# A change to a kernel

A Trainium2 kernel in raw Bass. Each change is traced through the code before it is run; then its result is given, and at the end why.

## The inputs

From the reference program:

~~~python
D_MODEL = 1024
BATCH = 1
SEQ = 256
DEPTH = 2
CHUNK = 64
MEM_LEN = 256
Q_BLOCK = 128
N_MIXERS = 2
DA_HEADS = 6
DA_HEAD_DIM = 64
DA_WIDTH = DA_HEADS * 2 * DA_HEAD_DIM
HG_HEADS = 6
HG_KEY_DIM = 128
HG_VAL_DIM = 128
HG_KEY_WIDTH = HG_HEADS * HG_KEY_DIM
HG_VAL_WIDTH = HG_HEADS * HG_VAL_DIM
MEM_HEADS = 4
MEM_HEAD_DIM = 64
MEM_WIDTH = MEM_HEADS * MEM_HEAD_DIM
MIX_WIDTH = DA_WIDTH + MEM_WIDTH
D_FF_DENSE = 2816
N_EXPERTS = 8
TOP_K = 2
D_FF_EXPERT = 3584
EPS = 1e-6
MASK_VALUE = -1e30
N_A = (DEPTH + 1) // 2
N_B = DEPTH // 2
F32 = jnp.float32
HEAD_DIM = 64
N_ATTN_HEADS = 8
N_KV_GROUPS = 2
GQA_RATIO = N_ATTN_HEADS // N_KV_GROUPS
ATTN_WIDTH = N_ATTN_HEADS * HEAD_DIM
N_MLP_GROUPS = 8
MLP_WIDTH = N_MLP_GROUPS * HEAD_DIM
MIX_WIDTH_2 = ATTN_WIDTH + MLP_WIDTH
KV_WIDTH = N_KV_GROUPS * HEAD_DIM
N_BRANCH = 3
GATE_WIDTH = N_ATTN_HEADS * N_BRANCH
IN_SIZES = [ATTN_WIDTH] + [KV_WIDTH] * 6 + [GATE_WIDTH, MLP_WIDTH, MLP_WIDTH]
ROT_DIM = HEAD_DIM // 4
def setup_inputs(seed=0):
    out = dict(first_inputs(seed))
    for name, value in second_inputs(seed + 1).items():
        if name != "x":
            out[name + "_2"] = value
    return out
def setup_inputs(seed=0):
    import zlib
    import numpy as np
    out = dict(_drawn_inputs(seed))
    spreads = {}
    factors = {'a_lam_q2': 2.778,
     'a_subln': 4.889,
     'a_mem_norm': 8.0,
     'b_norm_mix': 3.702,
     'b_out_norm': 7.601,
     'b_mem_norm': 8.0,
     'dense_norm': 3.977,
     'cmp_b1_2': 3.639,
     'gmlp_ln_g_2': 4.85,
     'gmlp_ln_b_2': 22.62,
     'ple_norm_g_2': 7.289,
     'moe_norm': 8.0}
    for name, (base, spread) in spreads.items():
        noise = np.random.default_rng([zlib.crc32(name.encode()), seed]).standard_normal(out[name].shape)
        drawn = base * np.exp(spread * noise) if base else spread * noise
        out[name] = __import__('jax').numpy.asarray(drawn.astype(out[name].dtype))
    for name, factor in factors.items():
        out[name] = (out[name] * factor).astype(out[name].dtype)
    return out
~~~

## The kernel

This version passes the check below. Parts that the changes do not touch are left out, as marked.

~~~python
import numpy as np
import concourse.bass as bass
from concourse import mybir
from concourse.alu_op_type import AluOpType as ALU
F32 = mybir.dt.float32
F32R = mybir.dt.float32r
I32 = mybir.dt.int32
U8 = mybir.dt.uint8
U32 = mybir.dt.uint32
ACT = mybir.ActivationFunctionType
AX_X = mybir.AxisListType.X
P = 128
S = 256
TT = S // P
D = 1024
KT = D // P
EPS = 1e-6
NEG = -1e30
FAR = 1e32
HEADS = 6
MEM_HEADS = 4
HD = 64
CH = 64
LAM_INIT = 0.8 - 0.6 * float(np.exp(-0.3 * 0))
SLOPES = [float(np.float32(2.0 ** (-8.0 * (h + 1) / HEADS))) for h in range(HEADS)]
FF = 2816
FE = 3584
NE = 8
TURN = 4
POOL_SHARE = 768
CAP = P
NH2 = 8
GROUPS = 2
NC = 15
CSTR = 16
PAIRS = 16
GW = 24
ETILES = FE // P
DENSE_AT = NE * ETILES
FFCOLS = 2 * D + D
SLOT = FFCOLS + 8
class Line:
    alone = None
    def __init__(self, nc, name, eng=None, step=1):
        self.nc, self.eng, self.step = nc, eng, step
        self.sem = nc.alloc_semaphore(name)
        self.reset()
    def reset(self):
        self.count, self.terms, self.seen = 0, (), {}
    def wait(self, *marks):
        for line, value, terms in marks:
            key = (line, terms)
            if self.seen.get(key, 0) >= value:
                continue
            self.seen[key] = value
            for loop, per_turn in terms:
                value = loop.index * per_turn + value
            self.eng.wait_ge(line.sem, value)
            if self.alone is not None and terms:
                self.eng.sem_inc(self.alone, 1)
    def mark(self, inst):
        inst.then_inc(self.sem, self.step)
        self.count += self.step
        return (self, self.count, self.terms)
    def __call__(self, marks, fn, *args, **kw):
        self.wait(*marks)
        return self.mark(fn(*args, **kw))
    def now(self):
        return (self, self.count, self.terms)
    def at(self, n):
        return (self, self.count + n * self.step, self.terms)
class Turns:
    met = None
    def __init__(self, nc, n, lines, per):
        self.nc, self.n, self.lines, self.per = nc, n, lines, per
        self.fori = nc.Fori(0, n)
    def __enter__(self):
        if any(q.terms for q in self.lines):
            for q in {q.eng: q for q in self.lines if q.eng is not None}.values():
                q.eng.sem_inc(self.met, 1)
        i = self.index = self.fori.__enter__()
        self.start = {q: q.count for q in self.lines}
        for q in self.lines:
            k = self.per.get(q, 0)
            q.terms += ((self, k),) if k else ()
            q.seen = {}
        return i
    def __exit__(self, *exc):
        for q in self.lines:
            k = self.per.get(q, 0)
            if exc[0] is None:
                assert q.count - self.start[q] == k, (q.sem.name, q.count - self.start[q], k)
            q.count = self.start[q] + self.n * k
            q.terms = q.terms[:-1] if k else q.terms
            q.seen = {}
        return self.fori.__exit__(*exc)
def before(mark):
    line, value, terms = mark
    assert value - terms[-1][1] > 0, (line.sem.name, value, terms)
    return (line, value - terms[-1][1], terms)
class Bank:
    def __init__(self, ap):
        self.ap, self.free = ap, ()
class Ring:
    def __init__(self, nc, sp, W, lines, split):
        self.nc, self.sp, self.W, self.lines, self.split = nc, sp, W, lines, split
        self.reset()
    def reset(self, slot_free=(), parts_free=()):
        self.free = [slot_free] * len(self.lines)
        self.parts_free = [parts_free] * 2
        self.sources, self.arrival, self.ready = [], {}, {}
        self.loaded = self.released = self.taken = 0
    def plan(self, sources, raw=False):
        self.sources += [(s, raw) for s in sources]
        self._fill()
    def _fill(self):
        n = len(self.lines)
        while self.loaded < len(self.sources) and self.loaded < self.released + n:
            k = self.loaded % n
            src = self.sources[self.loaded][0]
            self.sp.wait(*self.free[k])
            self.arrival[self.loaded] = self.lines[k].mark(
                self.nc.sync.dma_start(self.W[:, k, 0:src.shape[-1]], src))
            self.loaded += 1
    def _split(self, c):
        if c < len(self.sources) and not self.sources[c][1] and c not in self.ready:
            k = c % len(self.lines)
            width = self.sources[c][0].shape[-1]
            parity = c % 2
            made, read = self.split(self.W[:, k, :], width, parity, (self.arrival[c],), self.parts_free[parity])
            self.free[k] = read
            self.ready[c] = (parity, made)
            self.released = c + 1
            self._fill()
    def take(self):
        c = self.taken
        self._split(c)
        self.taken += 1
        return self.ready[c]
    def taken_by(self, mark):
        self.parts_free[(self.taken - 1) % 2] = (mark,)
        self._split(self.taken)
    def take_raw(self):
        c = self.taken
        self.taken += 1
        return self.W[:, c % len(self.lines), :], self.arrival[c]
    def taken_raw_by(self, mark):
        self.free[(self.taken - 1) % len(self.lines)] = (mark,)
        self.released = self.taken
        self._fill()
        self._split(self.taken)
def program(nc, dr, out):
    vec, act_e, pe_e, pool_e, sync = nc.vector, nc.scalar, nc.tensor, nc.gpsimd, nc.sync
    V = Line(nc, "vector_done", vec)
    A = Line(nc, "scalar_done", act_e)
    T = Line(nc, "tensor_done", pe_e)
    G = Line(nc, "gpsimd_done", pool_e)
    SP = Line(nc, "sync_done", sync)
    Turns.met = nc.alloc_semaphore("loop_entered")
    SP.alone = Turns.met
    AS = Line(nc, "high_part_split", act_e)
    VS = Line(nc, "low_part_split", vec)
    GS = Line(nc, "low_part_split_gpsimd", pool_e)
    TF = Line(nc, "ff_tensor_done", pe_e)
    VF = Line(nc, "ff_vector_done", vec)
    AF = Line(nc, "ff_scalar_done", act_e)
    VG = Line(nc, "gather_vector_done", vec)
    slots = [Line(nc, f"slot{k}_loaded", step=16) for k in range(TURN)]
    const_in = Line(nc, "constants_loaded", step=16)
    SEEDED = (TF, VF, AF, AS, VS, GS)
    mem_in = Line(nc, "memory_loaded", step=16)
    layer_in = Line(nc, "layer_loaded", step=16)
    stored = Line(nc, "result_stored", step=16)
    lines = [V, A, T, G, SP, AS, VS, GS, TF, VF, AF, VG, *slots, const_in, mem_in, layer_in]
    def seed():
        for q in SEEDED:
            q.eng.sem_inc(q.sem, 64)
            q.count += 64
    seed()
    def sb(name, shape, dt=F32):
        return nc.alloc_sbuf_tensor(name, shape, dt)
    X = sb("residual", [P, TT, D])
    HT = sb("hidden_columns", [P, KT, S])
    XN = sb("normalised_rows", [P, TT, D])
    HH = sb("hidden_columns_high", [P, KT, S], F32R)
    HL = sb("hidden_columns_low", [P, KT, S], F32R)
    KVB = sb("memory_keys_values_b", [P, 4, S])
    WH = sb("weights_high", [P, 2, 2 * D], F32R)
    WL = sb("weights_low", [P, 2, 2 * D], F32R)
    DH = sb("down_weights_high", [P, 2, D], F32R)
    DL = sb("down_weights_low", [P, 2, D], F32R)
    W = sb("weight_ring", [P, TURN, SLOT])
    AH = sb("gated_columns_high", [P, 2, S], F32R)
    AL = sb("gated_columns_low", [P, 2, S], F32R)
    GC = sb("gated_columns", [P, 2, S])
    SG = sb("silu_columns", [P, 2, S])
    IDENT = sb("identity", [P, P])
    DIST = sb("distance", [P, 384])
    CAUS = sb("causal", [P, 384])
    LEVEL = sb("level_masks", [P, 8, P], U8)
    RESET = sb("chunk_reset", [P, S])
    TRIL = sb("keep_lower", [P, P])
    ROPE = sb("rope", [P, TT, 16])
    CROPE = sb("rope_compressed", [NC, 16])
    CMPA = sb("compressed_mask_add", [P, TT, NC])
    CMPK = sb("compressed_mask_keep", [P, TT, NC])
    IOTA = sb("expert_numbers", [P, NE])
    PLACE = sb("place_numbers", [P, CAP])
    ONES = sb("ones", [P, P])
    GAINS = sb("gains", [P, 7, KT])
    SMALL = sb("small_parameters", [P, 10])
    LBL = sb("bound_logits", [P, HEADS])
    ROUT = sb("router", [P, KT, NE])
    FING = sb("row_gain", [P, D])
    ST = sb("statistics", [P, 160])
    STI = sb("indices", [P, 16], U32)
    ARENA = sb("arena", [P, 11264])
    PS = nc.alloc_psum_tensor("banks", [P, 8, 512], F32)
    banks = [Bank(PS[:, b, :]) for b in range(8)]
    def f32(ap):
        return ap.bitcast(F32)
    def split_part(raw, high, low, n, share, arrived, free):
        AS.wait(*arrived)
        VS.wait(*arrived)
        h = AS(free, act_e.copy, high[:, 0:n], raw[:, 0:n])
        v = VS((h, *free), vec.tensor_tensor, low[:, 0:n - share], raw[:, 0:n - share], f32(high[:, 0:n - share]),
               ALU.subtract)
        if not share:
            return (h, v)
        GS.wait(*arrived)
        g = GS((h, *free), pool_e.tensor_tensor, low[:, n - share:n], raw[:, n - share:n],
               f32(high[:, n - share:n]), ALU.subtract)
        return (h, v, g)
    def split_chunk(raw, width, parity, arrived, free):
        made = split_part(raw, WH[:, parity, :], WL[:, parity, :], width, 0, arrived, free)
        return made, made
    ring = Ring(nc, SP, W, slots, split_chunk)
    def product(to, lh, ll, rh, rl, first, last):
        pe_e.matmul(to, lh, rh, start=first, stop=False)
        pe_e.matmul(to, lh, rl, start=False, stop=False)
        return pe_e.matmul(to, ll, rh, start=False, stop=last)
    used = [0]
    def room(*shape):
        n = int(np.prod(shape))
        a, used[0] = used[0], used[0] + n
        assert used[0] <= 11264, used[0]
        ap = ARENA[:, a:a + n]
        if len(shape) == 2:
            ap = ap.rearrange("p (a b) -> p a b", a=shape[0])
        if len(shape) == 3:
            ap = ap.rearrange("p (a b c) -> p a b c", a=shape[0], b=shape[1])
        return ap
    stat_used = [0]
    def stat(n=1):
        if stat_used[0] + n > 160:
            stat_used[0] = 0
        a = stat_used[0]
        stat_used[0] += n
        return ST[:, a:a + n]
    def spread(ap, n):
        return ap.unsqueeze(2).broadcast_to([ap.shape[0], ap.shape[1], n])
    def root(ssq, n, width, ready):
        m = V(ready, vec.tensor_scalar, ssq, ssq, 1.0 / width, EPS, ALU.mult, ALU.add)
        m = A((m,), act_e.activation, ssq, ssq, ACT.Sqrt)
        return V((m,), vec.reciprocal, ssq, ssq)
    def turn(src, n, gain, dst, ready, free=()):
        marks, k = [], 0
# ... lines 268 to 289 left out
        return tuple(marks[-8:])
    def rms_scale(src, dst, width, ready, free=()):
        ssq = stat(TT)
        marks = []
        for t in range(TT):
            marks.append(A((*ready, *free), act_e.activation, dst[:, t, :], src[:, t, :], ACT.Square,
                           accum_out=ssq[:, t:t + 1]))
        r = root(ssq, TT, width, tuple(marks))
        return tuple(A((r,), act_e.activation, dst[:, t, :], src[:, t, :], ACT.Copy, scale=ssq[:, t:t + 1])
                     for t in range(TT))
    def norm_columns(src, gain, dst, ready, free=()):
        m = rms_scale(src, XN, D, ready, (T.now(), V.now()))
        return turn(lambda t, c: XN[:, t, c * P:(c + 1) * P], KT, gain, dst, m, free)
    bank_turn = [0]
    def next_bank():
        bank_turn[0] += 1
        return banks[4 + bank_turn[0] % 4]
# ... lines 307 to 326 left out
    def copy_to(dst, scale=1.0, func=ACT.Copy):
        def go(c, seen, m):
            return (A((m,), act_e.activation, dst[:, 2 * c:2 * c + 2, :], seen, func, scale=scale),)
        return go
    def copy_rows(dst, scale=1.0, func=ACT.Copy):
        def go(c, seen, m):
            return (A((m,), act_e.activation, dst[:, :, c * 256:(c + 1) * 256], seen, func, scale=scale),)
        return go
    def add_rows(dst):
        def go(c, seen, m):
            part = dst[:, :, c * 256:(c + 1) * 256]
            return (V((m,), vec.tensor_tensor, part, part, seen, ALU.add),)
        return go
    TRI = [(0, P, 0), (1, S, P)]
    FULL = [(0, S, 0), (1, S, S)]
    def attend(heads, segs, q_of, k_of, v_of, prepare, finish, ready, bufs, vw, keys=P, keep=None, maps=1):
        ncol = max(c + n for _, n, c in segs)
        P_, PT = bufs
        state = {}
        def scores(h):
            got = []
            for m in range(maps):
                bank = banks[(h * maps + m) % 4]
                T.wait(*ready, *bank.free)
                for q, n, c in segs:
                    last = pe_e.matmul(bank.ap[:, c:c + n], q_of(h, m, q), k_of(h, m, n), start=True, stop=True)
                got.append((bank, T.mark(last)))
            state[h] = got
# ... lines 355 to 443 left out
    KVA = room(4, S)
    MT = room(KT, S)
    LEVEL4 = room(8, P).bitcast(I32)
    for dst, name in ((X, "x"), (IDENT, "ident"), (DIST, "dist"), (CAUS, "causal"), (LEVEL4, "levels"),
                      (RESET, "reset"), (TRIL, "tri"), (ROPE, "rope"), (CROPE, "crope"), (CMPA, "cmp_add"),
                      (CMPK, "cmp_keep"), (IOTA, "iota"), (PLACE, "place"), (GAINS, "gains"), (SMALL, "small"), (LBL, "b_lb_logits"),
                      (ROUT, "moe_router")):
        const_in.mark(act_e.dma_start(dst if name == "levels" else dst[:], dr[name]))
    consts = const_in.now()
    mem_in.mark(act_e.dma_start(XN[:], dr["mem"]))
    ring.plan([dr[w][c] for w in ("a_w_mem_kv", "b_w_mem_kv") for c in range(2)]
              + [dr["a_w_in"][c] for c in range(10)] + [dr["a_w_out"][c] for c in range(4)])
    ones = V((), vec.memset, ONES[:, :], 1.0)
    for q in (V, A, T, G):
        q.wait(consts)
    V((), vec.tensor_copy, LEVEL[:, :, :], LEVEL4)
    g_amix, g_amem, g_bmix, g_bmem, g_dense, g_moe = (GAINS[:, i, :] for i in range(6))
    LAM = sb("lambda", [P, 1])[:, :]
    prod = stat(2)
# ... lines 463 to 471 left out
    GA = sb("gain_a", [P, KT])[:, :]
    GB = sb("gain_b", [P, KT])[:, :]
# ... lines 474 to 477 left out
    LB = sb("bound", [P, HEADS])[:, :]
    OMLB = sb("one_less_bound", [P, HEADS])[:, :]
# ... lines 480 to 484 left out
    lb_ready = V((m,), vec.tensor_scalar, OMLB, LB, -1.0, 1.0, ALU.mult, ALU.add)
    m = tuple(A((mem_in.now(),), act_e.activation, HT[:, 4 * t:4 * t + 4, :].rearrange("p a b -> p (a b)"),
                XN[:, t, :], ACT.Square, accum_out=ST[:, 150 + t:151 + t]) for t in range(TT))
    r = root(ST[:, 150:152], TT, D, m)
# ... lines 489 to 500 left out
    def mixer_memory(kv, qm, O, ready, bufs):
        kT, v = kv[:, 0:2, :], kv[:, 2:4, :]
        def rows_of(h):
            return slice(64 * (h % 2), 64 * (h % 2) + 64)
        def finish(h, seen, tot, m):
            return V((m,), vec.tensor_tensor, O[:, :, 768 + h * HD:768 + (h + 1) * HD], seen, spread(tot, HD),
                     ALU.mult)
        return attend(MEM_HEADS, FULL, lambda h, m, q: qm[rows_of(h), h // 2, q * P:(q + 1) * P],
                      lambda h, m, n: kT[rows_of(h), h // 2, 0:n], lambda h, i: v[:, i, h * HD:(h + 1) * HD],
                      None, finish, (*memory_kv, *ready), bufs, HD)
    def head_norm(O, ready):
        heads = O[:, :, 0:768]
        ssq = stat(TT * HEADS)
        for t in range(TT):
            sq = A(ready, act_e.activation, XN[:, t, 0:768], heads[:, t, :], ACT.Square)
        sq = V((sq,), vec.tensor_reduce, ssq.rearrange("p (t h) -> p t h", t=TT),
               XN[:, :, 0:768].rearrange("p t (h e) -> p t h e", h=HEADS), AX_X, ALU.add)
        r = root(ssq, 12, P, (sq,))
        for t in range(TT):
            part = heads[:, t, :].rearrange("p (h e) -> p h e", h=HEADS)
            r2 = V((r,), vec.tensor_tensor, part, part, spread(ssq[:, t * HEADS:(t + 1) * HEADS], P), ALU.mult)
        return r2
# ... lines 523 to 525 left out
    O = room(TT, D)
# ... lines 527 to 531 left out
    def half(m):
        return slice(64 * m, 64 * m + 64)
    def with_distance(h, mine, raw, ready):
        return V(ready, vec.scalar_tensor_tensor, mine, DIST[:, :], -SLOPES[h], raw, ALU.mult, ALU.add)
    def diff_out(h, seen, tot, m):
        return A((m,), act_e.copy, O[:, :, h * P:(h + 1) * P], seen)
# ... lines 538 to 545 left out
    def start_anew():
        nc.all_engine_barrier()
        for q in lines:
            pool_e.sem_clear(q.sem)
            q.reset()
        nc.all_engine_barrier()
        ring.reset()
        for b in banks:
            b.free = ()
        seed()
    class Swiglu:
        vector_ops, scalar_ops = 3, 1
        def __call__(self, ff, j, gate, up, made):
            w, b = ff.width, j % 2
            a = AF((made, ff.tile_done(j - 2)), act_e.activation, SG[:, b, 0:w], gate, ACT.Silu)
            return self.parts(ff, j, a, SG[:, b, 0:w], up, ())
        def parts(self, ff, j, a, one, other, ready):
            w, b = ff.width, j % 2
            v = VF((a, *ready, ff.tile_done(j - 2)), vec.tensor_tensor, GC[:, b, 0:w], one, other, ALU.mult)
            v = VF((v, ff.down_done(j - 2)), vec.tensor_copy, AH[:, b, 0:w], GC[:, b, 0:w])
            return VF((v,), vec.tensor_tensor, AL[:, b, 0:w], GC[:, b, 0:w], f32(AH[:, b, 0:w]), ALU.subtract)
    class Conv(Swiglu):
        vector_ops, scalar_ops = 9, 1
        def __call__(self, ff, j, gate, up, made):
            c = W[:, j % TURN, FFCOLS:FFCOLS + 8]
            VF.wait(made, ff.tile_done(j - 1))
            done = []
            for i, src in enumerate((gate, up)):
                k, buf = c[:, 4 * i:4 * i + 4], CV[:, i, :]
                v = VF((), vec.tensor_scalar, buf, src, k[:, 2:3], k[:, 3:4], ALU.mult, ALU.add)
                v = VF((v,), vec.scalar_tensor_tensor, buf[:, 1:S], src[:, 0:S - 1], k[:, 1:2], buf[:, 1:S],
                       ALU.mult, ALU.add)
                done.append(VF((v,), vec.scalar_tensor_tensor, buf[:, 2:S], src[:, 0:S - 2], k[:, 0:1],
                               buf[:, 2:S], ALU.mult, ALU.add))
            a = AF((done[0], ff.tile_done(j - 2)), act_e.activation, SG[:, j % 2, :], CV[:, 0, :], ACT.Silu)
            return self.parts(ff, j, a, SG[:, j % 2, :], CV[:, 1, :], (done[1],))
    class Chunks:
        def __init__(self, ap, first, width=FFCOLS):
            self.ap, self.first, self.width = ap, first, width
        def __call__(self, n):
            at = self.first + n
            if isinstance(at, int):
                return self.ap[at]
            return self.ap[bass.ds(at, 1)].rearrange("o p n -> (o p) n")
    def fold_rows(dst):
        def go(m):
            for t in range(TT):
                VF((m,), vec.tensor_tensor, dst[:, t, :], dst[:, t, :],
                   PS[:, 2 * t:2 * t + 2, :].rearrange("p a b -> p (a b)"), ALU.add)
        go.ops = TT
        return go
    class FeedForward:
        def __init__(self, chunks, width, gate_tile, fold):
            self.chunks, self.width, self.gate_tile, self.fold = chunks, width, gate_tile, fold
            v = gate_tile.vector_ops
            self.per = {TF: 2 * TURN, VF: v * TURN + fold.ops, AF: gate_tile.scalar_ops * TURN,
                        VS: 2 * TURN, AS: 2 * TURN, GS: TURN, **{q: 16 for q in slots}}
            self.places = {"gate_up": (TF, lambda j: 2 * j if j else 1),
                           "down": (TF, lambda j: 2 * j + 3 if j < TURN - 1 else 2 * TURN),
                           "tile": (VF, lambda j: v * (j + 1)),
                           "split_down": (VS, lambda j: 2 * j + 2),
                           "split_gate_up_gpsimd": (GS, lambda j: j if j else TURN)}
        def at(self, kind, j):
            if j >= 0:
                return self.marks[kind, j]
            line, place = self.places[kind]
            return (line, self.start[line] - self.per[line] + place(j + TURN), line.terms)
        def tile_done(self, j):
            return self.at("tile", j)
        def down_done(self, j):
            return self.at("down", j)
        def begin(self, first=0):
            SP.wait(*[m for marks in ring.free for m in marks])
            self.load(0, first)
            for q in (VS, AS, GS):
                q.wait(*ring.parts_free[0], *ring.parts_free[1])
            self.split_gate_up(0, slots[0].now(), ())
        def load(self, j, tile):
            slots[j % TURN].mark(sync.dma_start(W[:, j % TURN, 0:self.chunks.width], self.chunks(tile)))
        def split_gate_up(self, j, arrived, free):
            return split_part(W[:, j % TURN, 0:2 * D], WH[:, j % 2, :], WL[:, j % 2, :], 2 * D, POOL_SHARE,
                              (arrived,), free)
        def split_down(self, j, free):
            return split_part(W[:, j % TURN, 2 * D:3 * D], DH[:, j % 2, :], DL[:, j % 2, :], D, 0, (), free)[1]
        def tiles(self, n, first, more):
            self.n, self.marks = n, {}
            self.start = {q: q.count for q in (TF, VF, VS, GS)}
            split = {0: (VS.now(), GS.now())}
            for j in range(n):
                if j + 1 < n or more:
                    tile = first + j + 1
                    if not isinstance(tile, int):
                        tile = sync.snap(tile)
                    SP.wait(self.at("split_down", j + 1 - TURN),
                            self.at("split_gate_up_gpsimd", j + 1 - TURN) if j + 1 < TURN else split[0][1],
                            self.tile_done(j + 1 - TURN))
                    self.load(j + 1, tile)
                    split[j + 1] = self.split_gate_up(j + 1, slots[(j + 1) % TURN].now(),
                                                      (self.at("gate_up", j - 1),))
                    self.marks["split_gate_up_gpsimd", j + 1] = split[j + 1][-1]
                self.marks["split_down", j] = self.split_down(j, (self.down_done(j - 2),))
                self.gate_up(j, split[j])
                if j:
                    self.down(j - 1)
            self.down(n - 1)
            self.fold(TF.now())
        def gate_up(self, j, split):
            w = self.width
            bank = banks[4 + j % 2]
            wh, wl = (x[:, j % 2, :].rearrange("p (k n) -> p k n", k=KT) for x in (WH, WL))
            TF.wait(*split, self.tile_done(j - 2))
            for h in range(2):
                for i in range(KT):
                    last = product(bank.ap[:, h * 256:h * 256 + w], wh[:, i, h * P:(h + 1) * P],
                                   wl[:, i, h * P:(h + 1) * P], HH[:, i, 0:w], HL[:, i, 0:w], i == 0, i == KT - 1)
            made = self.marks["gate_up", j] = TF.mark(last)
            self.marks["tile", j] = self.gate_tile(self, j, bank.ap[:, 0:w], bank.ap[:, 256:256 + w], made)
        def down(self, j):
            TF.wait(self.at("split_down", j), self.tile_done(j))
            if j == 0:
                TF.wait((VF, self.start[VF], VF.terms))
            for t in range(self.width // P):
                cut = slice(t * P, (t + 1) * P)
                for h in range(2):
                    cols = slice(h * 512, (h + 1) * 512)
                    last = product(banks[2 * t + h].ap, AH[:, j % 2, cut], AL[:, j % 2, cut], DH[:, j % 2, cols],
                                   DL[:, j % 2, cols], j == 0, j == self.n - 1)
            self.marks["down", j] = TF.mark(last)
        def turns(self, n, first=0):
            with Turns(nc, n, lines, self.per) as i:
                self.tiles(TURN, first + i * TURN, True)
        def run(self, tiles, ready):
            TF.wait(*ready)
            VF.wait(*ready)
            for b in banks:
                TF.wait(*b.free)
            self.turns(tiles // TURN)
            if tiles % TURN:
                self.tiles(tiles % TURN, tiles // TURN * TURN, False)
            return self.end()
        def end(self):
            done = TF.now(), VF.now(), AF.now(), VS.now(), AS.now(), GS.now()
            for b in banks:
                b.free = done
            ring.reset((VS.now(), GS.now(), VF.now()), (TF.now(),))
            return done
    class GatheredFeedForward(FeedForward):
        def __init__(self, chunks, fold):
            super().__init__(chunks, CAP, Swiglu(), fold)
            self.per.update({TF: 3 * TURN, VF: 2 * TURN + fold.ops, AF: 2 * TURN})
            n = TURN
            self.places.update({
                "gate_up": (TF, lambda j: (1, 2)[j] if j < 2 else 3 * j - 2),
                "turned": (TF, lambda j: 3 if j == 0 else 3 * j + 2 if j < n - 1 else 3 * n - 2),
                "down": (TF, lambda j: 3 * j + 6 if j < n - 2 else 3 * n - (n - 1 - j)),
                "multiplied": (VF, lambda j: 2 * j if j else 1),
                "tile": (VF, lambda j: 2 * j + 3 if j < n - 1 else 2 * n),
                "split_down": (VS, lambda j: 2 * j + 3 if j < n - 1 else 2 * n)})
        def tiles(self, n, first, more):
            self.n, self.marks = n, {}
            self.start = {q: q.count for q in (TF, VF, VS, GS)}
            split = {0: (VS.now(), GS.now())}
            for j in range(n):
                tile = sync.snap(first + j + 1)
                SP.wait(self.at("split_down", j + 1 - TURN),
                        self.at("split_gate_up_gpsimd", j + 1 - TURN) if j + 1 < TURN else split[0][1])
                self.load(j + 1, tile)
                split[j + 1] = self.split_gate_up(j + 1, slots[(j + 1) % TURN].now(), (self.at("gate_up", j - 1),))
                self.marks["split_gate_up_gpsimd", j + 1] = split[j + 1][-1]
                if j:
                    self.marks["split_down", j - 1] = self.split_down(j - 1, (self.down_done(j - 3),))
                self.gate_up(j, split[j])
                if j:
                    self.turn_tile(j - 1)
                if j > 1:
                    self.down(j - 2)
            self.marks["split_down", n - 1] = self.split_down(n - 1, (self.down_done(n - 3),))
            self.turn_tile(n - 1)
            self.down(n - 2)
            self.down(n - 1)
            for (kind, j), mark in self.marks.items():
                if kind in self.places and kind != "split_gate_up_gpsimd":
                    line, place = self.places[kind]
                    assert mark[1] == self.start[line] + place(j), (kind, j)
            self.fold(TF.now())
        def gate_up(self, j, split):
            bank, b = banks[4 + j % 2], j % 2
            wh, wl = (x[:, b, :].rearrange("p (k n) -> p k n", k=KT) for x in (WH, WL))
            TF.wait(*split, self.tile_done(j - 2))
            for i in range(KT):
                last = product(bank.ap[:, 0:2 * P], HH[:, i, 0:CAP], HL[:, i, 0:CAP], wh[:, i, :], wl[:, i, :],
                               i == 0, i == KT - 1)
            made = self.marks["gate_up", j] = TF.mark(last)
            a = AF((made, self.at("multiplied", j - 2)), act_e.activation, SG[:, b, 0:P], bank.ap[:, 0:P], ACT.Silu)
            self.marks["multiplied", j] = VF((a, self.at("turned", j - 2)), vec.tensor_tensor, GC[:, b, 0:P],
                                             SG[:, b, 0:P], bank.ap[:, P:2 * P], ALU.mult)
        def turn_tile(self, j):
            b = j % 2
            to = banks[4 + b].ap[:, 2 * P:3 * P]
            turned = self.marks["turned", j] = TF((self.at("multiplied", j),), pe_e.transpose, to, GC[:, b, 0:P],
                                                  IDENT[:, :])
            h = AF((turned, self.down_done(j - 2)), act_e.copy, AH[:, b, 0:CAP], to)
            self.marks["tile", j] = VF((h,), vec.tensor_tensor, AL[:, b, 0:CAP], to, f32(AH[:, b, 0:CAP]),
                                       ALU.subtract)
# ... lines 750 to 758 left out
    QK = HT[:, 0:HEADS, :]
    AIN = room(HEADS, TT, P)
    ACR = FING[:, 0:HEADS * P].rearrange("p (h n) -> p h n", h=HEADS)
    O = XN
    mq = project(3, h_ready, copy_to(qT), "columns")
    def forget(c, seen, m):
        a = A((m,), act_e.activation, F_[:, 2 * c:2 * c + 2, :], seen, ACT.Sigmoid)
        b = A((m,), act_e.activation, kT[:, 2 * c:2 * c + 2, :], seen, ACT.Sigmoid, scale=-1.0)
        return (b,)
# ... lines 768 to 802 left out
        def cut(ap):
            return ap.rearrange("p h (b s n) -> p (h b) s n", s=2, n=n)
# ... lines 805 to 819 left out
    def chunk(ap, c):
        return ap[:, :, c * CH:(c + 1) * CH]
    def wide(ap):
        return ap.broadcast_to([P, HEADS, CH])
# ... lines 824 to 841 left out
        bank.free = (A((mc,), act_e.copy, ACR[:, h0:h0 + w, :],
                       bank.ap[:, 0:w * P].rearrange("p (h n) -> p h n", h=w)),)
# ... lines 844 to 858 left out
    SQ = QK.rearrange("p h n -> p (h n)").rearrange("p (t n) -> p t n", t=TT)
# ... lines 860 to 877 left out
    PICK, PICKT, YA, HE = room(TT, CAP), room(TT, P), room(D), room(KT, CAP)
    SEL, RANK, COMB = room(TT, NE + 1), room(TT, NE + 1), room(TT, NE + 1)
    SHIFT = room(TT)
    COUNT = sb("expert_counts", [P, NE + 1], I32)
    def fold_expert(m):
        VF((m,), vec.tensor_tensor, YA, YA, PS[:, 0:2, :].rearrange("p a b -> p (a b)"), ALU.add)
    fold_expert.ops = 1
# ... lines 885 to 900 left out
        bank.free = (m,)
# ... lines 902 to 930 left out
    def pick(e, rank, free):
        V.wait(*free)
        for t in range(TT):
            m = V((), vec.tensor_scalar, PICK[:, t, :], PLACE[:, :], rank(t), SEL[:, t, bass.ds(e, 1)],
                  ALU.is_equal, ALU.mult)
        return m
    def gather(picked):
        for b in range(2):
            bank = banks[2 + b]
            T.wait(picked, *bank.free)
            for c in range(4):
                for t in range(TT):
                    last = pe_e.matmul(bank.ap[:, c * CAP:(c + 1) * CAP], XN[:, t, (4 * b + c) * P:(4 * b + c + 1) * P],
                                       PICK[:, t, :], start=t == 0, stop=t == 1)
            m = T.mark(last)
            part = slice(4 * b, 4 * b + 4)
            m = VG((m,), vec.tensor_tensor, HE[:, part, :], bank.ap.rearrange("p (c n) -> p c n", c=4),
                   spread(g_moe[:, part], CAP), ALU.mult)
            bank.free = (m,)
            h = A((m, TF.now()), act_e.copy, HH[:, part, 0:CAP], HE[:, part, :])
            VG((h, TF.now()), vec.tensor_tensor, HL[:, part, 0:CAP], HE[:, part, :], f32(HH[:, part, 0:CAP]),
               ALU.subtract)
    def turn_pick(picked):
        T.wait(picked, *banks[6].free)
        for t in range(TT):
            last = pe_e.transpose(banks[6].ap[:, t * P:(t + 1) * P], PICK[:, t, :], IDENT[:, :])
        m = T.mark(last)
        banks[6].free = (A((m, T.now()), act_e.copy, PICKT, banks[6].ap[:, 0:TT * P].rearrange("p (t n) -> p t n", t=TT)),)
    def scatter(e):
        T.wait(VF.now(), A.now())
        for k, (t, h) in enumerate(((0, 0), (0, 1), (1, 0), (1, 1))):
            bank = banks[(6, 2, 3, 7)[k]]
            T.wait(*bank.free)
            m = T((), pe_e.matmul, bank.ap, PICKT[:, t, :], YA[:, h * 512:(h + 1) * 512], start=True, stop=True)
            part = X[:, t, h * 512:(h + 1) * 512]
            bank.free = (V((m,), vec.scalar_tensor_tensor, part, bank.ap, COMB[:, t, bass.ds(e, 1)], part, ALU.mult,
                           ALU.add),)
    def empty_sum():
        return V((T.now(),), vec.memset, YA, 0.0)
    TF.wait(ranked)
    for b in banks:
        TF.wait(*b.free)
        V.wait(*b.free)
    picked = pick(0, lambda t: RANK[:, t, 0:1], (ranked,))
    gather(picked)
    turn_pick(picked)
    ETURNS = ETILES // TURN
    once = {T: 7, V: 7, VG: 4, A: 3}
    with Turns(nc, NE, lines, {**once, **{q: ETURNS * k for q, k in experts.per.items()}}) as e:
        for b in banks:
            b.free = ()
        TF.wait(VG.now())
        VF.wait(empty_sum())
        picked = pick(e + 1, lambda t: RANK[:, t, bass.ds(e + 1, 1)], (T.now(),))
        T.wait(V.now())
        experts.turns(ETURNS, e * ETILES)
        gather(picked)
        scatter(e)
        turn_pick(picked)
    V.wait(layer_in.now())
    nc.all_engine_barrier()
    with nc.If(nc.values_load(COUNT[0:1, NE:NE + 1], min_val=0, max_val=S) > CAP):
        with nc.Fori(0, NE) as e:
            with nc.If(nc.values_load(COUNT[0:1, bass.ds(e, 1)], min_val=0, max_val=S) > CAP):
                start_anew()
                experts.begin(e * ETILES)
                for t in range(TT):
                    m = V((), vec.tensor_scalar, SHIFT[:, t:t + 1], RANK[:, t, bass.ds(e, 1)], float(-CAP), None, ALU.add)
                picked = pick(e, lambda t: SHIFT[:, t:t + 1], (m,))
                gather(picked)
                turn_pick(picked)
                TF.wait(VG.now())
                VF.wait(empty_sum())
                experts.turns(ETURNS, e * ETILES)
                scatter(e)
                SP.wait(VS.now(), GS.now())
    start_anew()
    m = rms_scale(X, XN, D, (), ())
    for t in range(TT):
        m2 = V(m, vec.tensor_tensor, X[:, t, :], XN[:, t, :], FING[:, :], ALU.mult)
    NL = 2
    PL = sb("layer_columns", [P, 536])
    B2 = sb("compressed_bias", [NC, 2, HD])
    with nc.Fori(0, NL) as layer:
        start_anew()
        def of_layer(name, c=0, n=1):
            return dr[name][bass.ds(layer * n + c, 1)].rearrange("o p n -> (o p) n")
        used[0] = 0
        ZQK, ZV, ZC = room(TT, 768), room(TT, 256), room(TT, 256)
        SPARE = XN[:, :, :].rearrange("p a b -> p (a b)")
        ZD = SPARE[:, 0:1024].rearrange("p (a b) -> p a b", a=TT)
        ZT = SPARE[:, 1024:2048].rearrange("p (a b) -> p a b", a=4)
        FL, HC = room(2, GROUPS * NC, PAIRS), room(2, 2, GROUPS * NC)
        KVC, KCT, QKT = room(4 * HD)[0:NC], room(NC), room(6, S)
        MX, VV, WS, LN = room(TT, D), room(TT, 512), room(8, P), room(2, 512)
        GT = room(TT, GW)
        CV = ARENA[:, 0:512].rearrange("p (a b) -> p a b", a=2)
        PLT = ARENA[:, 512:1024].rearrange("p (a b) -> p a b", a=2)
        buf = [SPARE[:, 512 * i:512 * (i + 1)] for i in range(4)]
        p_bufs = [buf[0].unsqueeze(1), buf[1].unsqueeze(1)], [buf[2], buf[3]]
        for dst, src in ((PL[:, :], of_layer("layer_columns")),
# ... lines 1032 to 1034 left out
                         (FING[:, :], of_layer("post_mix_g").broadcast_to([P, D]))):
            layer_in.mark(act_e.dma_start(dst, src))
        params = layer_in.now()
        ring.plan([of_layer("w_in", c, 9) for c in range(9)])
        ring.plan([of_layer("cmp_w1", c, 4) for c in range(4)], raw=True)
# ... lines 1040 to 1049 left out
        def evac_qk(c, seen, m):
            return (A((m,), act_e.activation, ZQK[:, :, c * 256:(c + 1) * 256], seen, ACT.Copy,
                      scale=HD ** -0.5 if c < 2 else 1.0),)
# ... lines 1053 to 1068 left out
        RT = VV[:, 0, 0:384]
# ... lines 1070 to 1096 left out
        bank.free = (gates,)
# ... lines 1098 to 1130 left out
        bank.free = (m,)
        RT = HT[:, 0:2, :].rearrange("p a b -> p (a b)")[:, 0:384]
# ... lines 1133 to 1137 left out
        bank.free = (kct_ready,)
        def add_mask(mask):
            def go(h, mine, raw, ready):
                return V(ready, vec.tensor_tensor, mine, raw, mask, ALU.add)
            return go
        V.wait(gates)
        def branch(br):
            def finish(h, seen, tot, m):
                o = MX[:, :, h * HD:(h + 1) * HD]
                w = stat(TT)
                g = V((m,), vec.tensor_tensor, w, tot, GT[:, :, 3 * h + br], ALU.mult)
                if br == 0:
                    return V((g,), vec.tensor_tensor, o, seen, spread(w, HD), ALU.mult)
                for t in range(TT):
                    g = V((g,), vec.scalar_tensor_tensor, o[:, t, :], seen[:, t, :], w[:, t:t + 1], o[:, t, :],
                          ALU.mult, ALU.add)
                return g
            return finish
        def query(h, m, q):
            return QKT[half(h // 4), h % 4, q * P:(q + 1) * P]
# ... lines 1158 to 1163 left out
            def value(h, i, br=br):
                c = ((br - 1) * GROUPS + h // 4) * HD
                return ZV[:, i, c:c + HD]
# ... lines 1167 to 1206 left out
        def add_normed(gain, ready):
            m = rms_scale(XN, MX, D, ready, (T.now(), V.now()))
            for t in range(TT):
                v = V((m[t],), vec.tensor_tensor, MX[:, t, :], MX[:, t, :], gain, ALU.mult)
                v = V((v,), vec.tensor_tensor, X[:, t, :], X[:, t, :], MX[:, t, :], ALU.add)
            return v
# ... lines 1213 to 1222 left out
        p_in = layer_in.mark(act_e.dma_start(PLT.rearrange("p a b -> p (a b)"), of_layer("p_columns")))
        V.wait(layer_in.now())
        x_ready = add_normed(FING[:, :], done)
        h_ready = norm_columns(X, g_ple, HT, (x_ready,), (x_ready,))
        w, arrived = ring.take_raw()
        w = w[:, 0:2 * D].rearrange("p (k n) -> p k n", k=2)
        T.wait(arrived, layer_in.now())
        for b in banks[0:4]:
            T.wait(*b.free)
# ... lines 1232 to 1239 left out
        for t in range(TT):
            v = V((*gm, ple), vec.tensor_tensor, MX[:, t, :], MX[:, t, :],
                  PS[:, 2 * t:2 * t + 2, :].rearrange("p a b -> p (a b)"), ALU.mult)
            v = V((v,), vec.tensor_tensor, X[:, t, :], X[:, t, :], MX[:, t, :], ALU.add)
    stored.mark(sync_wait_store(SP, (V.now(),), sync, out, X))
    sync.wait_ge(stored.sem, stored.count)
def sync_wait_store(SP, ready, sync, out, X):
    SP.wait(*ready)
    return sync.dma_start(out, X[:])
def constants():
# ... lines 1250 to 1252 left out
    def tri(a):
        return np.concatenate([a[0:P, 0:P], a[P:S, :]], axis=1).astype(f)
# ... lines 1255 to 1262 left out
    def rope(pos):
        ang = pos.astype(f)[:, None] * inv[None, :]
        return np.concatenate([np.cos(ang), np.sin(ang)], axis=1).astype(f)
# ... lines 1266 to 1273 left out
def chunked(w, n=256):
    K, N = w.shape
    return w.reshape(K // P, P, N // n, n).transpose(2, 1, 0, 3).reshape(N // n, P, K // P * n)
def columns(g):
    return g.reshape(-1, P).T
def rows(a):
    return a.reshape(TT, P, -1).transpose(1, 0, 2)
def ff_chunks(gate_up, down, extra=None):
    F = down.shape[0]
    gu = gate_up.reshape(KT, P, 2, F // P, P).transpose(3, 1, 0, 2, 4).reshape(F // P, P, 2 * D)
    parts = [gu, down.reshape(F // P, P, D)]
    if extra is not None:
        parts.append(extra)
    return np.concatenate(parts, axis=2)
def lay_out(a):
    L = {"x": rows(a["x"][0]), "mem": rows(a["mem"][0])}
# ... lines 1290 to 1309 left out
    NLAY = a["w_in_2"].shape[0]
# ... lines 1311 to 1344 left out
def kernel(**inputs):
# ... lines 1346 to 1349 left out
    for name, a in {**lay_out({k: np.asarray(v) for k, v in inputs.items()}), **constants()}.items():
        a = np.ascontiguousarray(a)
        arrays[f"in_{name}"] = a
        dr[name] = nc.dram_tensor(f"in_{name}", a.shape, mybir.dt.from_np(a.dtype), kind="ExternalInput").ap()
    out = nc.dram_tensor("out_rows", (P, TT, D), F32, kind="ExternalOutput").ap()
# ... lines 1355 to 1358 left out
~~~

## The check

Each version is built for the chip and then run in the instruction-level simulator with its race detector on. The run must end, and the outputs must be finite and agree with the reference within bounds. A version can fail by a data race, a semaphore race, a deadlock, NaN or inf, wrong values, a read of memory that it has not written, or a refusal by the build. The simulator fills memory that was never written with NaN and refuses most reads of bytes that still belong to an earlier tile.

## Change 1, to the kernel above

~~~diff
--- before.py
+++ after.py
@@ -166,12 +166,13 @@
     AF = Line(nc, "ff_scalar_done", act_e)
     VG = Line(nc, "gather_vector_done", vec)
     slots = [Line(nc, f"slot{k}_loaded", step=16) for k in range(TURN)]
+    down_slots = [Line(nc, f"down_slot{k}_loaded", step=16) for k in range(TURN)]
     const_in = Line(nc, "constants_loaded", step=16)
     SEEDED = (TF, VF, AF, AS, VS, GS)
     mem_in = Line(nc, "memory_loaded", step=16)
     layer_in = Line(nc, "layer_loaded", step=16)
     stored = Line(nc, "result_stored", step=16)
-    lines = [V, A, T, G, SP, AS, VS, GS, TF, VF, AF, VG, *slots, const_in, mem_in, layer_in]
+    lines = [V, A, T, G, SP, AS, VS, GS, TF, VF, AF, VG, *slots, *down_slots, const_in, mem_in, layer_in]
     def seed():
         for q in SEEDED:
             q.eng.sem_inc(q.sem, 64)
@@ -182,6 +183,7 @@
     X = sb("residual", [P, TT, D])
     HT = sb("hidden_columns", [P, KT, S])
     XN = sb("normalised_rows", [P, TT, D])
+    DUMMY = sb("nothing", [P, 1])[:, :]
     HH = sb("hidden_columns_high", [P, KT, S], F32R)
     HL = sb("hidden_columns_low", [P, KT, S], F32R)
     KVB = sb("memory_keys_values_b", [P, 4, S])
@@ -453,6 +455,7 @@
     mem_in.mark(act_e.dma_start(XN[:], dr["mem"]))
     ring.plan([dr[w][c] for w in ("a_w_mem_kv", "b_w_mem_kv") for c in range(2)]
               + [dr["a_w_in"][c] for c in range(10)] + [dr["a_w_out"][c] for c in range(4)])
+    A.wait(V((), vec.memset, DUMMY, 0.0))
     ones = V((), vec.memset, ONES[:, :], 1.0)
     for q in (V, A, T, G):
         q.wait(consts)
@@ -598,11 +601,12 @@
         def __init__(self, chunks, width, gate_tile, fold):
             self.chunks, self.width, self.gate_tile, self.fold = chunks, width, gate_tile, fold
             v = gate_tile.vector_ops
-            self.per = {TF: 2 * TURN, VF: v * TURN + fold.ops, AF: gate_tile.scalar_ops * TURN,
-                        VS: 2 * TURN, AS: 2 * TURN, GS: TURN, **{q: 16 for q in slots}}
+            self.per = {TF: 2 * TURN, VF: v * TURN + fold.ops, AF: gate_tile.scalar_ops * TURN + 1,
+                        VS: 2 * TURN, AS: 2 * TURN, GS: TURN, **{q: 16 for q in (*slots, *down_slots)}}
             self.places = {"gate_up": (TF, lambda j: 2 * j if j else 1),
                            "down": (TF, lambda j: 2 * j + 3 if j < TURN - 1 else 2 * TURN),
                            "tile": (VF, lambda j: v * (j + 1)),
+                           "split_gate_up": (VS, lambda j: 2 * j - 1),
                            "split_down": (VS, lambda j: 2 * j + 2),
                            "split_gate_up_gpsimd": (GS, lambda j: j if j else TURN)}
         def at(self, kind, j):
@@ -617,32 +621,43 @@
         def begin(self, first=0):
             SP.wait(*[m for marks in ring.free for m in marks])
             self.load(0, first)
+            self.load_down(0, first)
             for q in (VS, AS, GS):
                 q.wait(*ring.parts_free[0], *ring.parts_free[1])
             self.split_gate_up(0, slots[0].now(), ())
         def load(self, j, tile):
-            slots[j % TURN].mark(sync.dma_start(W[:, j % TURN, 0:self.chunks.width], self.chunks(tile)))
+            slots[j % TURN].mark(sync.dma_start(W[:, j % TURN, 0:2 * D], self.chunks(tile)[:, 0:2 * D]))
+        def load_down(self, j, tile):
+            n = self.chunks.width
+            down_slots[j % TURN].mark(sync.dma_start(W[:, j % TURN, 2 * D:n], self.chunks(tile)[:, 2 * D:n]))
+        def load_next(self, j, first, split):
+            tile = first + j + 1
+            if not isinstance(tile, int):
+                tile = sync.snap(tile)
+            old = j + 1 - TURN
+            SP.wait(self.at("split_gate_up", old) if old < 0 else split[0][0],
+                    self.at("split_gate_up_gpsimd", old) if old < 0 else split[0][1])
+            self.load(j + 1, tile)
+            SP.wait(self.at("split_down", old), self.tile_done(old))
+            self.load_down(j + 1, tile)
+            split[j + 1] = self.split_gate_up(j + 1, slots[(j + 1) % TURN].now(), (self.at("gate_up", j - 1),))
+            self.down_arrival[j + 1] = down_slots[(j + 1) % TURN].now()
+            self.marks["split_gate_up", j + 1] = split[j + 1][1]
+            self.marks["split_gate_up_gpsimd", j + 1] = split[j + 1][2]
         def split_gate_up(self, j, arrived, free):
             return split_part(W[:, j % TURN, 0:2 * D], WH[:, j % 2, :], WL[:, j % 2, :], 2 * D, POOL_SHARE,
                               (arrived,), free)
         def split_down(self, j, free):
-            return split_part(W[:, j % TURN, 2 * D:3 * D], DH[:, j % 2, :], DL[:, j % 2, :], D, 0, (), free)[1]
+            return split_part(W[:, j % TURN, 2 * D:3 * D], DH[:, j % 2, :], DL[:, j % 2, :], D, 0,
+                              (self.down_arrival[j],), free)[1]
         def tiles(self, n, first, more):
             self.n, self.marks = n, {}
             self.start = {q: q.count for q in (TF, VF, VS, GS)}
-            split = {0: (VS.now(), GS.now())}
+            split, self.down_arrival = {0: (VS.now(), GS.now())}, {0: down_slots[0].now()}
+            AF((), act_e.activation, DUMMY, DUMMY, ACT.Silu)
             for j in range(n):
                 if j + 1 < n or more:
-                    tile = first + j + 1
-                    if not isinstance(tile, int):
-                        tile = sync.snap(tile)
-                    SP.wait(self.at("split_down", j + 1 - TURN),
-                            self.at("split_gate_up_gpsimd", j + 1 - TURN) if j + 1 < TURN else split[0][1],
-                            self.tile_done(j + 1 - TURN))
-                    self.load(j + 1, tile)
-                    split[j + 1] = self.split_gate_up(j + 1, slots[(j + 1) % TURN].now(),
-                                                      (self.at("gate_up", j - 1),))
-                    self.marks["split_gate_up_gpsimd", j + 1] = split[j + 1][-1]
+                    self.load_next(j, first, split)
                 self.marks["split_down", j] = self.split_down(j, (self.down_done(j - 2),))
                 self.gate_up(j, split[j])
                 if j:
@@ -692,7 +707,7 @@
     class GatheredFeedForward(FeedForward):
         def __init__(self, chunks, fold):
             super().__init__(chunks, CAP, Swiglu(), fold)
-            self.per.update({TF: 3 * TURN, VF: 2 * TURN + fold.ops, AF: 2 * TURN})
+            self.per.update({TF: 3 * TURN, VF: 2 * TURN + fold.ops, AF: 2 * TURN + 1})
             n = TURN
             self.places.update({
                 "gate_up": (TF, lambda j: (1, 2)[j] if j < 2 else 3 * j - 2),
@@ -700,18 +715,15 @@
                 "down": (TF, lambda j: 3 * j + 6 if j < n - 2 else 3 * n - (n - 1 - j)),
                 "multiplied": (VF, lambda j: 2 * j if j else 1),
                 "tile": (VF, lambda j: 2 * j + 3 if j < n - 1 else 2 * n),
+                "split_gate_up": (VS, lambda j: j if j < 2 else 2 * j - 2),
                 "split_down": (VS, lambda j: 2 * j + 3 if j < n - 1 else 2 * n)})
         def tiles(self, n, first, more):
             self.n, self.marks = n, {}
             self.start = {q: q.count for q in (TF, VF, VS, GS)}
-            split = {0: (VS.now(), GS.now())}
+            split, self.down_arrival = {0: (VS.now(), GS.now())}, {0: down_slots[0].now()}
+            AF((), act_e.activation, DUMMY, DUMMY, ACT.Silu)
             for j in range(n):
-                tile = sync.snap(first + j + 1)
-                SP.wait(self.at("split_down", j + 1 - TURN),
-                        self.at("split_gate_up_gpsimd", j + 1 - TURN) if j + 1 < TURN else split[0][1])
-                self.load(j + 1, tile)
-                split[j + 1] = self.split_gate_up(j + 1, slots[(j + 1) % TURN].now(), (self.at("gate_up", j - 1),))
-                self.marks["split_gate_up_gpsimd", j + 1] = split[j + 1][-1]
+                self.load_next(j, first, split)
                 if j:
                     self.marks["split_down", j - 1] = self.split_down(j - 1, (self.down_done(j - 3),))
                 self.gate_up(j, split[j])
~~~

### Trace

1. The hunks in order:
   - `down_slots`: four new semaphores, stepped by 16 and added to `lines`.
   - `DUMMY`: [128, 1] fp32 in SBUF. VectorE sets it to 0.0 and ScalarE waits for that.
   - `per`: AF gains 1, and each `down_slots` line gains 16.
   - `places`: a new kind `split_gate_up` on VS.
   - `load` is cut to W columns 0:2D. `load_down` moves columns 2D:width. `begin` issues both.
   - `load_next` replaces the load block and its SP waits in both `tiles`.
   - `split_down` now waits for `self.down_arrival[j]`.
   - Each `tiles` call starts with a Silu on `DUMMY`.
   - `GatheredFeedForward`: AF is `2 * TURN + 1`, with its own `split_gate_up` place.

2. `DUMMY`: is it written before it is read, and are successive in-place Silus ordered? `A.wait(V((), vec.memset, DUMMY, 0.0))` sits on the ScalarE queue before any Silu. Within a turn, the AF activation of tile 2 waits for VF progress past tile 0, and that VF work waited for an AF mark counted after the dummy. For gathered, "multiplied" of tile 0 gives the same chain. So the next turn's Silu follows a wait reaching the previous one. The operand is legal for ScalarE, and `DUMMY` itself is 4 bytes per partition. Closed.

3. Do the counts match? AF per dense turn is `scalar_ops * 4 + 1`: one dummy plus four activations, 5. Gathered has two AF operations per tile plus one, 9. VF, TF, VS, AS and GS add no operation. A turn loads tiles j+1 = 1, 2, 3, 4 into slots 1, 2, 3, 0, so every down line gets 16. The outer expert loop multiplies every entry of `experts.per` by 7, down lines included. The `Turns` assertion holds.

4. Is `split_gate_up` placed rightly? Dense VS order is gu(1)=1, sd(0)=2, gu(2)=3, sd(1)=4, gu(3)=5, sd(2)=6, gu(4)=7, sd(3)=8. The place `2 * j - 1` gives 1, 3, 5 for the looked-up tiles 1, 2, 3. Gathered order is gu(1)=1, gu(2)=2, sd(0)=3, gu(3)=4, sd(1)=5, gu(4)=6, sd(2)=7, sd(3)=8. The place gives 1, 2, 4 and, for tile 4, 6, so the closing assertion in gathered `tiles` holds too. Indices `[1]` and `[2]` of the split result are VS and GS because `POOL_SHARE` is 768. Closed.

5. Can `load(j + 1)` overwrite raw gate/up columns in use? For j = 0 to 2, `old` is -3 to -1 and SP waits for the previous turn's VS and GS marks of that tile. ScalarE's read is covered because the VS subtraction waited for the AS copy. For j = 3, `split[0]` covers tile 0. At the first turn, `begin` has waited for `ring.free`, and the 64 seeded counts keep the looked-up values positive. Closed.

6. Does `Conv` still see its taps? They lie in W columns FFCOLS:FFCOLS+8, which now arrive by `load_down`, while `made` implies only the gate/up arrival. In dense `tiles`, `self.split_down(j, ...)` precedes `self.gate_up(j, ...)`, and `split_part` executes `VS.wait(*arrived)` on VectorE, the same queue that later issues the Conv reads. That blocks them until the down load has landed. Reuse is covered by `self.tile_done(old)`.

7. Does the new SP order make a cycle? In gathered trip j, `load_down(j + 1)` waits for sd(j-3) and tile(j-3). At j = 3 both belong to tile 0, recorded in trip 1. VectorE issued that tile's work in trip 1, before the split of tile 4. At j = 0, tile(-3) is VF place 5 of the previous turn, already queued. Nothing those marks need depends on the load being issued. No cycle.

8. Is every down load awaited? In trip 3 of a gathered turn, `load_next(3, ...)` loads tile 4 of the turn into slot 0 by two DMAs. `slots[0]` is awaited at once, in `split_gate_up(4, ...)`. `down_slots[0]` is stored in `down_arrival[4]`, but `split_down` in this turn runs for tiles 0 to 3 only. The next turn picks it up as `{0: down_slots[0].now()}`, so middle turns are fine.

9. What follows the last turn? With 8 experts and 7 turns each, the last turn starts at tile 7*28 + 24 = 220 and prefetches tile 224, which lies at `DENSE_AT`. No later turn follows in this loop. The subsequent lines are `gather`, `scatter`, `turn_pick`, `V.wait(layer_in.now())` and `nc.all_engine_barrier()`. None names `down_slots`. Formerly the single DMA into slot 0 was covered, since VS, AS and GS each waited for `slots[0]` before splitting tile 224's gate/up part. That cover no longer extends to columns 2D:3D.

10. Does something else order it? After the overflow branch, `start_anew()` performs a barrier and then `pool_e.sem_clear(q.sem)` for every line, `down_slots[0]` among them. The Trainium skill says a DMA has landed only once its semaphore shows the full increment; an engine barrier orders instruction streams, not this `sync` load that nobody waited for. Hence the final 16 increments are unordered with the clear. Late increments would also land on the zeroed count. The overflow branch ends with `SP.wait(VS.now(), GS.now())`, which misses this line as well.

11. Is there a data consequence? The layer section's ring fills write 2D columns at most in the printed packing, so the pending bytes are next written by the convolution feed-forward's `load_down(0)`, if its omitted lines call `begin`. That would be a write to the same bytes, but later than the clear. The dense run ends with `more` False (22 = 5*4 + 2), so both remainder tiles are split and nothing is left pending there.

12. Weighing: counts, places, taps and queue order hold. The unawaited down half of the prefetched tile 224 is certain on every path, because `load_next` is unconditional in gathered `tiles` and `start_anew()` always follows the expert loop. The clear meets it first, ahead of any overlapping write. In time the 512 KiB would probably land long before, so values would likely be right, but no wait orders it. The forecast is a semaphore race at `sem_clear` of `down_slots[0]`.

Verdict before the run: it fails with a semaphore race (chance of passing: 9 in 100).

### Result

The version failed with a semaphore race.

~~~text
SemaphoreRace: Pool (I-6463) clears semaphore 117:down_slot0_loaded from 1008 to 0 but is not ordered after these increments of it, which may then land after it:
  SP (I-5215) (incremented it to 1008)
~~~

## Trying a fix

Steps 8 to 10 found this. The 1008 increments of `down_slot0_loaded` are 16 * (1 + 5) from the dense part and 16 * (1 + 56) from the experts, assuming one `begin` each. The last 16 need a wait before each clear, on both paths.

~~~diff
--- before.py
+++ after.py
@@ -1000,5 +1000,5 @@
         scatter(e)
         turn_pick(picked)
-    V.wait(layer_in.now())
+    V.wait(layer_in.now(), down_slots[0].now())
     nc.all_engine_barrier()
     with nc.If(nc.values_load(COUNT[0:1, NE:NE + 1], min_val=0, max_val=S) > CAP):
@@ -1016,5 +1016,5 @@
                 experts.turns(ETURNS, e * ETILES)
                 scatter(e)
-                SP.wait(VS.now(), GS.now())
+                SP.wait(VS.now(), GS.now(), down_slots[0].now())
     start_anew()
     m = rms_scale(X, XN, D, (), ())
~~~

VectorE now waits for all 1008 before the barrier that precedes either clear, and SP waits for 128 at the end of each overflow trip. Both loops have closed by then, so the counts are plain totals that the issued DMAs reach, and no deadlock should follow. The remaining risk is the convolution feed-forward after the clear: its left-out call may prefetch without a wait, although 22 tiles, if likely there too, leave nothing pending. Chance of passing: 87 in 100.

The patched version passed the check.

The run confirms that the two added waits remove the race and that no later fault fails the check; the overflow hunk was not tested alone, and the patched version was not run on a chip. The patch cures the fault and keeps both split loads and the early Silu. VectorE, and SP in the overflow loop, now also wait for an unused down half. The forecast's remark on the convolution call rested on left-out lines.

## Why change 1 failed

The Trainium skill's page "DMA: Bandwidth & Descriptors" gives the deciding rule: a DMA has landed only when its semaphore has the full count. The barrier in `start_anew()` waits for no such count, as the message shows. In the passing kernel one DMA filled the whole slot, and VS, AS and GS waited for `slots[0]` before the barrier. A chip is exposed too: increments landing after the clear could let a later wait pass early, though no run on a chip shows how often.

The trace in hindsight. Step 10 decided it, built on steps 8 and 9, which hold. Step 11 is incomplete: it names the convolution run as the next writer of the pending bytes, but if the overflow branch is taken, `experts.begin(e * ETILES)` issues `load_down(0, first)` into the same columns earlier, still after a clear. Step 10's remark on the overflow branch is answered by the wait added there; no message shows that path failing. Step 11 partly rested on left-out lines (the `cmp_w1` widths, whether the convolution run calls `begin`). In the patched version the pending load is awaited before either writer, and no fault of the convolution run showed.

To carry over. When one prefetch DMA is split into two with separate semaphores, check that the last, unused prefetch still has a wait on each half before the semaphores are cleared.
